# A change to a kernel

A Trainium2 kernel in raw Bass. Each change is traced through the code before it is run; then its result is given, and at the end why.

## The inputs

From the reference program:

~~~python
D_MODEL = 1024
BATCH = 1
SEQ = 256
DEPTH = 1
N_MEM = 256
D_MIX = D_MODEL
HEAD_DIM = 64
NSA_HEADS = 8
NSA_KV_HEADS = 2
NSA_WIDTH = NSA_HEADS * HEAD_DIM
NSA_KV_WIDTH = NSA_KV_HEADS * HEAD_DIM
CONV_WIDTH = D_MIX - NSA_WIDTH
CONV_K = 3
CMP_LEN = 32
CMP_STRIDE = 16
CMP_HIDDEN = 256
SEL_LEN = 64
N_SEL = 16
WINDOW = 512
Q_BLK = 128
ROPE_THETA = 10000.0
XATTN_HEADS = 4
XATTN_HEAD_DIM = D_MODEL // XATTN_HEADS
N_EXPERTS = 32
TOP_K = 4
D_FF = D_MODEL
SWIGLU_LIMIT = 7.0
SWIGLU_ALPHA = 1.702
MOE_BLK = 128
RMS_EPS = 1e-5
NEG_INF = -1e30
FORCED = 1e30
IN_SIZES = (NSA_WIDTH, NSA_KV_WIDTH, NSA_KV_WIDTH, NSA_KV_WIDTH, NSA_KV_WIDTH, NSA_KV_WIDTH, NSA_KV_WIDTH, 3 * NSA_HEADS, CONV_WIDTH, CONV_WIDTH, CONV_WIDTH)
IN_COLS = NSA_WIDTH + 6 * NSA_KV_WIDTH + 3 * NSA_HEADS + 3 * CONV_WIDTH
kernel_name = 'hymba_nsa_shortconv_moe_block'
~~~

The reference program's inputs, by name, type and shape:

~~~text
x: float32 [1, 256, 1024]
mem: float32 [1, 256, 1024]
positions: int32 [1, 256]
g_mix_norm: float32 [1, 1024]
w_mix_in: float32 [1, 1024, 2840]
cmp_pos_k: float32 [1, 32, 64]
cmp_pos_v: float32 [1, 32, 64]
cmp_w1_k: float32 [1, 2048, 256]
cmp_b1_k: float32 [1, 256]
cmp_w2_k: float32 [1, 256, 64]
cmp_w1_v: float32 [1, 2048, 256]
cmp_b1_v: float32 [1, 256]
cmp_w2_v: float32 [1, 256, 64]
conv_w: float32 [1, 3, 512]
g_nsa_out: float32 [1, 512]
g_conv_out: float32 [1, 512]
w_mix_out: float32 [1, 1024, 1024]
g_xattn_norm: float32 [1, 1024]
g_mem_norm: float32 [1, 1024]
w_xq: float32 [1, 1024, 1024]
w_xkv: float32 [1, 1024, 2048]
w_xo: float32 [1, 1024, 1024]
g_moe_norm: float32 [1, 1024]
w_router: float32 [1, 1024, 32]
b_router: float32 [1, 32]
w_gate_up: float32 [1, 32, 1024, 2048]
b_gate_up: float32 [1, 32, 2048]
w_down: float32 [1, 32, 1024, 1024]
b_down: float32 [1, 32, 1024]
g_final: float32 [1024]
~~~

## The kernel

This version passes the check below. Parts that the changes do not touch are left out, as marked.

~~~python
import math
import numpy as np
import concourse.bass as bass
from concourse import mybir
from contextlib import ExitStack
F32 = mybir.dt.float32
F32R = mybir.dt.float32r
BF16 = mybir.dt.bfloat16
I32 = mybir.dt.int32
ALU = mybir.AluOpType
ACT = mybir.ActivationFunctionType
AX = mybir.AxisListType.X
P = 128
BANK = 512
D = 1024
S = 256
T = S // P
KC = D // P
HD = 64
G, J = 2, 4
# ... lines 21 to 23 left out
CC = CONVW // P
NCMP, CSTR, CLEN, CHID = 15, 16, 32, 256
MC = CLEN * HD // P
XH, XD = 4, 256
E = 32
FF = 1024
# ... lines 30 to 43 left out
def links(eng, default):
    count = {}
    def link(ins, sem=None):
        sem = default if sem is None else sem
        key = id(sem)
        count[key] = count.get(key, 0) + 1
        ins.then_inc(sem, 1)
        eng.wait_ge(sem, count[key])
    return link
def trunk(nc, x, mem, positions, g_mix_norm, w_mix_in, cmp_pos_k, cmp_pos_v, cmp_w1_k, cmp_b1_k,
# ... lines 54 to 57 left out
    with ctx:
        def sb(name, shape, dt=F32):
            return ctx.enter_context(nc.sbuf_tensor(name, shape, dt))
        def sem(name):
            return ctx.enter_context(nc.semaphore(name))
# ... lines 63 to 71 left out
        XM = sb("XM", [P, 4096])
        MK = sb("MK", [P, 2048 + SMALL])
        convT = sb("convT", [P, CC, S])
        A = sb("A", [P, 8192])
        H = sb("H", [P, T, D])
        XMT = sb("XMT", [P, 4096])
        QK = sb("QK", [P, 4096])
        for part, whole in ((QK_p, QK), (R_p, R), (XM_p, XM), (MK_p, MK), (convT_p, convT), (A_p, A), (H_p, H), (XMT_p, XMT)):
            assert nc.lookup_mloc(part).addr == nc.lookup_mloc(whole).addr
        XS_p, MV_p = XM_p[:, 0:2048], XM_p[:, 2048:4096]
        XS = XM[:, 0:2048].rearrange("p (t n) -> p t n", t=T)
# ... lines 83 to 85 left out
        MV = mem_raw
        xtf, mtf = XMT[:, 0:2048], XMT[:, 2048:4096]
        XT = xtf.rearrange("p (k n) -> p k n", k=KC)
        ROW_AT = [(R, R_p, kc * ROWC) for kc in range(6)] + [(R, R_p, 22528), (A, A_p, ROWB * ROWC)]
# ... lines 90 to 98 left out
        def early_sb(shape, dt=F32):
# ... lines 100 to 125 left out
        QA, KA = QK[:, 0:2048], QK[:, 2048:4096]
# ... lines 127 to 132 left out
        qT = QA[:, 1024:2048].rearrange("p (j n) -> p j n", j=J)
# ... lines 134 to 144 left out
        csm = early_sb([P, 16])
# ... lines 146 to 160 left out
        def raw(u):
# ... lines 162 to 202 left out
        mix_hi = [XS_p[:, (1 - part) * 1024:(2 - part) * 1024].rearrange("p (c n) -> p c n", c=4) for part in range(2)]
# ... lines 204 to 213 left out
        P2 = xsf.rearrange("p (t h n) -> p t h n", t=T, h=XH)
        qT2 = QA[:, :].rearrange("p (t c n) -> p t c n", t=T, c=KC)
        oT2 = mtf.rearrange("p (t c n) -> p t c n", t=T, c=KC)
        h_hi = XMT_p[:, 0:2048].rearrange("p (k n) -> p k n", k=KC)
        h_lo = XMT_p[:, 2048:4096].rearrange("p (k n) -> p k n", k=KC)
# ... lines 219 to 228 stand in the diff
        hT_b, selT_b, orow_b = sgm.rearrange("p (c n) -> p c n", c=4), gcl[:, 0:S], hmf
        junk = [A[:, 6144:7168], A[:, 6144:7168]]
        early_junk = convT[:].rearrange("p c n -> p (c n)")
        cvf = convT[:].rearrange("p c n -> p (c n)")
# ... lines 233 to 253 left out
        zer = mkf[:, 1894:1926]
# ... lines 255 to 260 left out
        late = ring[9]
# ... lines 262 to 266 left out
        ps = ctx.enter_context(nc.psum_tensor("ps", [P, 8 * BANK], F32))
        def bank(i, n=1):
            return ps[:, i * BANK:(i + n) * BANK]
# ... lines 270 to 274 left out
                                                      sem("pe_kT"))
        ld_x, ld_mem, ld_prm, ld_misc, ld_pos = [sem(f"ld_x{i}") for i in range(T)], sem("ld_mem"), sem("ld_prm"), sem("ld_misc"), sem("ld_pos")
        ld_row = [sem(f"ld_row{i}") for i in range(5)]
# ... lines 278 to 289 stand in the diff
        pe_prm, dve_prm, dve_eps = sem("pe_prm"), sem("dve_prm"), sem("dve_eps")
        dve_rope = sem("dve_rope")
        act_rows = sem("act_rows")
# ... lines 293 to 305 left out
        dve_sm = sem("dve_sm")
        pe_pv, act_osq = sem("pe_pv"), sem("act_osq")
        pe_ss, act_sst, pe_mo, dve_h1 = sem("pe_ss"), sem("act_sst"), sem("pe_mo"), sem("dve_h1")
# ... lines 309 to 315 stand in the diff
        arrived = [sem(f"arrived{i}") for i in range(RING)]
        freed = sem("freed")
        m_selx, m_selg, m_bsel, m_gath, m_xg = sem("m_selx"), sem("m_selg"), sem("m_bsel"), sem("m_gath"), sem("m_xg")
# ... lines 319 to 330 left out
        x_v = x.rearrange("o (t p) n -> p (o t) n", p=P)
        mem_v = mem.rearrange("o (t p) n -> p (o t) n", p=P)
        out_v = out.rearrange("o (t p) n -> p (o t) n", p=P)
# ... lines 334 to 341 stand in the diff
            return w.rearrange("(k p) n -> p k n", p=P)
        A_EXP, B_EXP = E - 2, E - 1
        def fill_no(k, j):
# ... lines 345 to 359 left out
        with nc.Block() as block:
            @block.sync
            def _(sp):
# ... lines 363 to 368 left out
                sp.dma_start(invf[:], inv_freq.to_broadcast([P, 32])).then_inc(ld_pos, 16)
# ... lines 370 to 405 left out
                for n in range(2):
                    sp.dma_start(w_o2[:, n], chunked(w_xo[0, :, n * BANK:(n + 1) * BANK])).then_inc(ld_o2, 16)
                def fill(e, j, slot):
                    if j < GU_FILLS:
                        src = w_gate_up[0, e, j * 2 * P:(j + 1) * 2 * P, :].rearrange("o (p c) n -> p (o c n)", c=2)
                    else:
                        f = (j - GU_FILLS) * 4 * P
                        src = w_down[0, e, f:f + 4 * P, :].rearrange("o (p c) n -> p (o c n)", c=4)
                    return sp.dma_start(ring[slot], src)
                for n, (k, j) in enumerate(STREAM):
                    if n == FILLS * A_EXP + 2:
                        sp.wait_ge(dve_flg, 1)
                        more = sp.value_load(flg[0:1, 1:2], min_val=0, max_val=1)
                        with sp.If(more > 0):
# ... lines 420 to 423 left out
                                        for i in range(FILLS):
                                            sp.wait_ge(g_freed, r * (E * FILLS) + e * FILLS + i + 1)
                                            fill(bass.ds(e, 1), i, spare_slot(i)).then_inc(g_arr[i % SPARE], 16)
# ... lines 427 to 443 stand in the diff
                        sp.wait_ge(pe_lg, T)
                    if n == 10:
                        sp.wait_ge(pe_cnt, T + 1)
# ... lines 447 to 449 left out
                    if n == FILLS * E - 1:
                        f = (j - GU_FILLS) * 4 * P
                        halves = w_down[0, k:k + 1, f:f + 4 * P, :].rearrange("o (p h c) n -> p h (o c n)", h=2, c=2)
                        sp.dma_start(ring[ring_slot(k, j)][:, 0:2 * D], halves[:, 0]).then_inc(arrived[ring_slot(k, j)], 16)
                        sp.dma_start(ring[ring_slot(k, j)][:, 2 * D:4 * D], halves[:, 1]).then_inc(ld_last, 16)
                    else:
                        fill(slice(k, k + 1), j, ring_slot(k, j)).then_inc(arrived[ring_slot(k, j)], 16)
                sp.wait_ge(freed, FILLS * A_EXP + GU_FILLS + 2)
                sp.dma_start(gfin, g_final.rearrange("(a n) -> a n", a=1).to_broadcast([P, D])).then_inc(ld_end, 16)
                for i in range(2 * T):
                    t, cols = i // 2, slice(i % 2 * BANK, (i % 2 + 1) * BANK)
# ... lines 461 to 464 left out
            def _(pool):
# ... lines 466 to 480 left out
                def weight_low(i):
                    c = MIX_ORDER[i]
                    pool.wait_ge(act_whi, i + 1)
                    nc.gpsimd.tensor_tensor(wo_lo[:, c, :], w_out[:, c, :], wo_hi[:, c, :], ALU.subtract).then_inc(pool_wlo, 1)
                pool.wait_ge(pe_unit, UNITS_X)
                nc.gpsimd.memset(blkf, 0.0).then_inc(pool_cst, 1)
                nc.gpsimd.memset(Pcf, 0.0).then_inc(pool_cst, 1)
                i = 0
                for n in range(T * J):
# ... lines 490 to 500 stand in the diff
                    link(nc.gpsimd.iota(bdiff[part * E:(part + 1) * E], pattern=[[0, SLOTS]], base=0, channel_multiplier=1,
# ... lines 502 to 508 stand in the diff
                                    allow_small_or_imprecise_dtypes=True), pool_moe)
# ... lines 510 to 516 stand in the diff
                def root(t, src, junk):
                    link(nc.scalar.activation(junk, src, ACT.Square, accum_out=ss[:, t:t + 1]))
                    return nc.scalar.activation(rst[:, t:t + 1], ss[:, t:t + 1], ACT.Sqrt, bias=eps[:], scale=1.0 / D)
                act.dma_start(gm_rows[:], g_mix_norm[0].rearrange("(k n) -> k n", n=P)).then_inc(ld_gain, 16)
                act.wait_ge(dve_eps, 1)
                link(nc.scalar.activation(rst[:, 0:1], eps[:], ACT.Sqrt))
                def x_high(b):
# ... lines 524 to 526 left out
                    for a in range(2):
                        c = 2 * b + a
                        nc.scalar.activation(x_hi[:, c, :], bank(3 + 4 * (b % 2))[:, a * S:(a + 1) * S], ACT.Copy,
                                             scale=gmx[:, c:c + 1]).then_inc(act_xhi, 1)
# ... lines 531 to 538 left out
                def unit_high(u):
# ... lines 540 to 551 left out
                    if u >= UNITS:
                        nc.scalar.activation(high(u), raw(u), ACT.Copy, scale=prm[:, R_XA + kc:R_XA + kc + 1]).then_inc(act_uhi, 1)
                    else:
                        nc.scalar.copy(high(u), raw(u)).then_inc(act_uhi, 1)
# ... lines 556 to 574 left out
                act.dma_start(b_rt[:], b_router.to_broadcast([P, E])).then_inc(ld_misc, 16)
# ... lines 576 to 580 left out
                def rows_out(t):
                    pr = bank(4 * t, 3)
                    nc.scalar.copy(kraw[:, t], pr[:, NSA:NSA + 768].rearrange("p (k n) -> p k n", k=3)[:, :, 0:P]).then_inc(act_rows, 1)
                    nc.scalar.activation(vrow[:, t, :, :], pr[:, 640:1408].rearrange("p (k n) -> p k n", k=3)[:, :, 0:P],
                                         ACT.Copy, scale=rst[:, t:t + 1]).then_inc(act_rows, 1)
# ... lines 586 to 599 left out
                for t in range(T):
                    nc.scalar.activation(u_sb[:, t, :], bank(UNIT_BANKS[1][t]), ACT.Copy, scale=rst[:, t:t + 1]).then_inc(act_cb, 1)
                    unit_high(19 + t)
                def mem_high(b):
                    act.wait_ge(pe_xmT, 4 + b + 1)
                    for a in range(2):
                        c = 2 * b + a
                        nc.scalar.activation(m_hi[:, c, :], bank((0, 4, 2, 6)[b])[:, a * S:(a + 1) * S], ACT.Copy,
                                             scale=prm[:, R_MEM + c:R_MEM + c + 1]).then_inc(act_xhi, 1)
                def taps_first(i):
# ... lines 610 to 613 left out
                    nc.scalar.activation(conv_y[:, i, :], uT, ACT.Copy, scale=prm[:, R_CW + 8 + i:R_CW + 8 + i + 1]).then_inc(act_cy, 1)
# ... lines 615 to 628 left out
                for t in range(T):
                    nc.scalar.activation(b_sb[:, t, :], bank(UNIT_BANKS[2][t]), ACT.Copy, scale=rst[:, t:t + 1]).then_inc(act_cb, 1)
                act.wait_ge(pe_cT, 1)
                nc.scalar.copy(qT[:, 0:2, :].rearrange("p a n -> p (a n)"), bank(0)).then_inc(act_qkT, 1)
                nc.scalar.copy(qT[:, 2:4, :].rearrange("p a n -> p (a n)"), bank(4)).then_inc(act_qkT, 1)
                nc.scalar.copy(kT.rearrange("p a n -> p (a n)"), bank(2)).then_inc(act_qkT, 1)
# ... lines 635 to 639 left out
                for c in range(CC):
                    nc.scalar.activation(mix_hi[1][:, c, :], conv_y[:, c, :], ACT.Copy,
                                         scale=prm[:, R_CNV + c:R_CNV + c + 1]).then_inc(act_thi, 1)
                def kv_out(i):
# ... lines 644 to 646 left out
                    nc.scalar.activation(dst[:, t, (q % 2) * BANK:(q % 2 + 1) * BANK], bank(UNIT_BANKS[3 + q][t]), ACT.Copy,
                                         scale=rst[:, 2 + t:3 + t]).then_inc(act_kv, 1)
# ... lines 649 to 666 left out
                def hidden_out():
                    act.wait_ge(pe_hid, 1)
                    nc.scalar.copy(hid, bank(3)[:, 0:CHID]).then_inc(act_hid, 1)
                def hidden_exp():
                    act.wait_ge(dve_hx, 1)
                    nc.scalar.activation(hy, hy, ACT.Exp, scale=-2.0 * 0.7978845608028654).then_inc(act_hs, 1)
# ... lines 673 to 675 left out
                def cmp_out():
                    act.wait_ge(pe_hid, 5)
                    nc.scalar.copy(PTc, bank(3)).then_inc(act_ce, 1)
                def weight_high(i):
# ... lines 680 to 685 left out
                    nc.scalar.copy(wo_hi[:, c, :], w_out[:, c, :]).then_inc(act_whi, 1)
                def o_high(t):
                    act.wait_ge(pe_pv, t + 1)
                    o = bank(7 if t == 0 else 3).rearrange("p (j n) -> p j n", j=J)
                    for j in range(J):
                        nc.scalar.activation(mix_hi[0][:, j, t * P:(t + 1) * P], o[:, j, :], ACT.Copy,
                                             scale=prm[:, R_NSA + j:R_NSA + j + 1]).then_inc(act_thi, 1)
# ... lines 693 to 725 left out
                nc.scalar.activation(gsr[:, 0:2], bank(3)[:, 0:2], ACT.Sqrt, bias=eps[:], scale=1.0 / CONVW).then_inc(act_sst, 1)
# ... lines 727 to 734 left out
                nc.scalar.activation(gsr[:, 2:4], bank(2)[:, 0:2], ACT.Sqrt, bias=eps[:], scale=1.0 / NSA).then_inc(act_sst, 1)
                def second(what, t, b, dst, scale=None):
                    act.wait_ge(pe_two, TWO[what, t])
                    nc.scalar.activation(dst, bank(b), ACT.Copy, scale=1.0 if scale is None else scale).then_inc(act_two, 1)
                def split_high(what, t, dst):
                    act.wait_ge(pe_two, TWO[what, t])
                    for h in range(2):
                        nc.scalar.copy(dst[:, 4 * h:4 * h + 4, :], bank(4 * t + h).rearrange("p (c n) -> p c n", c=4)).then_inc(act_sp, 1)
                def second_gain(what, t, row):
                    act.wait_ge(pe_two, TWO[what, t])
                    for c in range(4, KC):
                        ins = nc.scalar.activation(XT[:, c, t * P:(t + 1) * P], bank(4 * t + 1)[:, (c - 4) * P:(c - 3) * P],
                                                   ACT.Copy, scale=prm[:, row + c:row + c + 1])
                    ins.then_inc(act_two, 1)
                def last_half(x, t):
                    return x[:, t, 4:8, :].rearrange("p c n -> p (c n)")
                for u in range(UNITS + 4, UNITS + 8):
                    unit_high(u)
                for t in range(T):
                    act.wait_ge(dve_h1, T + t + 1)
                    root(t, H[:, t, :], sq_junk[t]).then_inc(act_rt, 1)
                    split_high("h1T", t, h_hi[:, :, t * P:(t + 1) * P])
# ... lines 757 to 760 left out
                second("q", 0, 3, XS[:, 0, BANK:D], rst[:, 0:1])
                second("qT", 0, 1, last_half(qT2, 0))
                act.wait_ge(dve_rt, 2)
                second("q", 1, 7, XS[:, 1, BANK:D], rst[:, 1:2])
                def exps2(t):
                    act.wait_ge(dve_m2, t + 1)
                    act.wait_ge(pe_two, TWO["qT", t])
                    for h in range(XH):
                        nc.scalar.activation(P2[:, t, h, :], bank(4 * t + 2, 2)[:, h * S:(h + 1) * S], ACT.Exp,
# ... lines 770 to 795 stand in the diff
                    root(t, H[:, t, :], junk[t]).then_inc(act_rt, 1)
                    if t == 0:
                        second_gain("h2T", t, R_MOE)
# ... lines 799 to 802 left out
                nc.scalar.copy(hmf, bank(X_BANK)).then_inc(m_xr, 1)
                def expert(k):
                    act.wait_ge(m_gcl, k + 1)
                    nc.scalar.activation(sgm, gcl, ACT.Sigmoid, scale=ALPHA).then_inc(m_sg, 1)
                    if k + 1 < E:
                        act.wait_ge(m_gath, k + 2)
                        nc.scalar.copy(hmf, bank(X_BANK)).then_inc(m_xr, 1)
                    act.wait_ge(m_tr, k + 1)
                    nc.scalar.copy(hmf, bank(O_BANK)).then_inc(m_hT, 1)
                    act.wait_ge(freed, FILLS * (k + 1))
                    nc.scalar.copy(orow, bank(O_BANK)).then_inc(m_o, 1)
# ... lines 814 to 817 left out
                with act.If(more > 0):
                    with act.Fori(0, ROUNDS - 1) as r:
                        on = act.value_load(flg[0:1, bass.ds(r + 1, 1)], min_val=0, max_val=1)
                        with act.If(on > 0):
                            with act.Fori(0, E) as e:
                                act.wait_ge(g_gath, r * (2 * E) + e * 2 + 1)
                                nc.scalar.copy(hmf, bank(X_BANK)).then_inc(g_sg, 1)
                                act.wait_ge(g_gcl, r * E + e + 1)
                                nc.scalar.activation(sgm, gcl, ACT.Sigmoid, scale=ALPHA).then_inc(g_sg, 1)
                                act.wait_ge(g_tr, r * E + e + 1)
                                nc.scalar.copy(hmf, bank(O_BANK)).then_inc(g_hT, 1)
                                act.wait_ge(g_freed, r * (E * FILLS) + e * FILLS + FILLS + SPARE)
                                nc.scalar.copy(orow, bank(O_BANK)).then_inc(g_o, 1)
                act.wait_ge(m_gcl, A_EXP + 1)
                nc.scalar.activation(sgm, gcl, ACT.Sigmoid, scale=ALPHA).then_inc(m_sg, 1)
                act.wait_ge(m_gath, B_EXP + 1)
                nc.scalar.copy(hmf, bank(X_BANK)).then_inc(m_xr, 1)
                act.wait_ge(m_tr, A_EXP + 1)
                nc.scalar.copy(hmf, bank(O_BANK)).then_inc(m_hT, 1)
                act.wait_ge(m_gcl, B_EXP + 1)
                nc.scalar.activation(sgm, gcl, ACT.Sigmoid, scale=ALPHA).then_inc(m_sg, 1)
                link(nc.scalar.activation(rst[:, 2:3], eps[:], ACT.Sqrt))
                act.wait_ge(m_tr, B_EXP + 1)
                nc.scalar.copy(sgm, bank(X_BANK)).then_inc(m_hT, 1)
                act.wait_ge(freed, DN_A)
                nc.scalar.copy(orow, bank(O_BANK)).then_inc(m_o, 1)
                act.wait_ge(freed, FILLS * E)
                nc.scalar.copy(orow_b, bank(U_BANK)).then_inc(m_o, 1)
# ... lines 846 to 851 left out
            def _(dve):
# ... lines 853 to 857 left out
                def x_low(b, half=range(2)):
                    for a in half:
                        c = 2 * b + a
                        dve.wait_ge(act_xhi, 2 * b + 2)
                        V.scalar_tensor_tensor(x_lo[:, c, :], bank(3 + 4 * (b % 2))[:, a * S:(a + 1) * S], gmx[:, c:c + 1],
                                               x_hi[:, c, :], ALU.mult, ALU.subtract).then_inc(dve_xlo, 1)
                def row_low(kc, cols=range(3)):
                    base, part, at = ROW_AT[kc]
                    for n in cols:
                        w = min(BANK, ROWC - n * BANK)
                        dve.wait_ge(act_rhi, 3 * kc + n + 1)
                        V.tensor_tensor(part[:, at + n * BANK:at + n * BANK + w], base[:, at + n * BANK:at + n * BANK + w],
                                        row_hi[kc % ROWB][:, n * BANK:n * BANK + w], ALU.subtract).then_inc(dve_rlo, 1)
                def unit_low(u):
                    dve.wait_ge(act_uhi, u + 1)
                    if u >= UNITS:
                        V.scalar_tensor_tensor(low(u), raw(u), prm[:, R_XA + u % KC:R_XA + u % KC + 1], high(u),
                                               ALU.mult, ALU.subtract).then_inc(dve_ulo, 1)
                    else:
                        V.tensor_tensor(low(u), raw(u), high(u), ALU.subtract).then_inc(dve_ulo, 1)
# ... lines 878 to 921 left out
                def rope(a1, a2, o1, o2, t, n, shape, sem_last):
# ... lines 923 to 994 left out
                def blocks(v):
                    dve.wait_ge(pool_cst, 6)
                    dve.wait_ge(pe_cT, v + 2)
                    for i in range(2):
                        rows = bank(6 - 2 * v)[i * HD:(i + 1) * HD, :].rearrange("p (g c m i) -> p g c m i", g=G, m=8, i=2)
                        for mh in range(2):
                            for g in range(G):
                                V.tensor_tensor(
                                    blk[i * HD:(i + 1) * HD, v, 8 * mh:8 * mh + 8, g * NCMP:(g + 1) * NCMP].rearrange("p m c -> p c m"),
                                    rows[:, g, mh:mh + NCMP, :, i],
                                    prm[i * HD:(i + 1) * HD, R_POS + 16 * v + 8 * mh:R_POS + 16 * v + 8 * mh + 8
                                        ].unsqueeze(1).to_broadcast([HD, NCMP, 8]), ALU.add).then_inc(dve_blk, 1)
# ... lines 1007 to 1068 left out
                def o_low(t):
                    o = bank(7 if t == 0 else 3).rearrange("p (j n) -> p j n", j=J)
                    for j in range(J):
                        dve.wait_ge(act_thi, CC + J * t + J)
                        V.scalar_tensor_tensor(mix_lo[0][:, j, t * P:(t + 1) * P], o[:, j, :], prm[:, R_NSA + j:R_NSA + j + 1],
                                               mix_hi[0][:, j, t * P:(t + 1) * P], ALU.mult, ALU.subtract).then_inc(dve_tlo, 1)
# ... lines 1075 to 1138 left out
                def gain_rows(what, t, row, n):
                    dve.wait_ge(pe_two, TWO[what, t + n])
                    V.tensor_tensor(XT[:, 4 * n:4 * n + 4, t * P:(t + 1) * P], bank(4 * t + n).rearrange("p (c n) -> p c n", c=4),
                                    prm[:, row + 4 * n:row + 4 * n + 4].unsqueeze(2).to_broadcast([P, 4, P]), ALU.mult
                                    ).then_inc(dve_two, 1)
                def first(what, t, b, dst):
                    dve.wait_ge(pe_two, TWO[what, t])
                    V.tensor_copy(dst, bank(b)).then_inc(dve_two, 1)
# ... lines 1147 to 1149 left out
                def first_half(x, t):
                    return x[:, t, 0:4, :].rearrange("p c n -> p (c n)")
                def split_low(what, t, high, low):
                    for h in range(2):
                        dve.wait_ge(act_sp, SPLIT[what, t] + h + 1)
                        V.tensor_tensor(low[:, 4 * h:4 * h + 4, :], bank(4 * t + h).rearrange("p (c n) -> p c n", c=4),
                                        high[:, 4 * h:4 * h + 4, :], ALU.subtract).then_inc(dve_sp, 1)
                def q_rows(t):
                    dve.wait_ge(pe_two, TWO["q", t])
                    V.tensor_scalar(XS[:, t, 0:BANK], bank(4 * t + 2), rst[:, t:t + 1], None, ALU.mult).then_inc(dve_two, 1)
                def max2(t):
                    dve.wait_ge(pe_s2, t + 1)
                    c = slice(XH * t, XH * (t + 1))
                    link(V.tensor_reduce(cnm[:, c], bank(4 * t + 2, 2).rearrange("p (h n) -> p h n", h=XH), AX, ALU.max,
                                         negate=True))
                    link(V.tensor_scalar(cnm[:, c], cnm[:, c], XD ** -0.5, None, ALU.mult), dve_m2)
                for t in range(T):
# ... lines 1167 to 1174 left out
                    split_low("h1T", t, h_hi[:, :, t * P:(t + 1) * P], h_lo[:, :, t * P:(t + 1) * P])
                    reciprocal_root(t, 0)
                    for u in range(*((UNITS + 8, UNITS + 12), (UNITS + 14, UNITS + 16))[t]):
                        unit_low(u)
                q_rows(0)
                first("qT", 0, 0, first_half(qT2, 0))
# ... lines 1181 to 1202 stand in the diff
                    link(V.tensor_tensor(hn, hn, bank(4 * t + 2 + n), ALU.add), dve_h2)
                def top_four(t):
                    dve.wait_ge(pe_lg, t + 1)
                    link(V.scalar_tensor_tensor(lg[:, t, :], bank(4 * t + 2)[:, 0:E], rst[:, t:t + 1], b_rt[:], ALU.mult, ALU.add))
# ... lines 1207 to 1210 left out
                    V.tensor_tensor_scan(cum[:, t, :], eq[:, t, :], zer, -4.0, ALU.add, ALU.add)
# ... lines 1212 to 1217 left out
                gain_rows("h2T", 0, R_MOE, 0)
                reciprocal_root(0, 1)
                token_rows(1, 0)
                gain_rows("h2T", 1, R_MOE, 0)
                token_rows(1, 1)
                gain_rows("h2T", 1, R_MOE, 1)
                dve.wait_ge(pool_moe, 9)
# ... lines 1225 to 1268 left out
                def expert(k):
# ... lines 1270 to 1283 left out
                    if k + 2 < E:
                        for ins in build_selx(selx, col(k + 2)):
                            ins.then_inc(m_selx, 1)
                    if k + 1 < E:
                        for ins in build_selg(selg, col(k + 1), col(k + 1)):
                            ins.then_inc(m_selg, 1)
# ... lines 1290 to 1294 left out
                with dve.If(more > 0):
# ... lines 1296 to 1300 left out
                    with dve.Fori(0, ROUNDS - 1) as r:
                        on = dve.value_load(flg[0:1, bass.ds(r + 1, 1)], min_val=0, max_val=1)
                        with dve.If(on > 0):
                            with dve.Fori(0, E) as e:
                                dve.wait_ge(g_y, r * E + e + 1)
                                for ins in build_selx(g_selx, bass.ds(r * E + e + E, 1)):
                                    ins.then_inc(g_sel, 1)
                                for ins in build_selg(g_selg, bass.ds(r * E + e + E, 1), bass.ds(e, 1)):
                                    ins.then_inc(g_sel, 1)
# ... lines 1310 to 1341 left out
                for ins in build_selg(selg, col(B_EXP), col(B_EXP)):
                    ins.then_inc(m_selg, 1)
# ... lines 1344 to 1347 left out
                dve.wait_ge(ld_end, 16)
# ... lines 1349 to 1356 left out
            def _(pe):
                mm = nc.tensor.matmul
# ... lines 1359 to 1377 left out
                def rows(kc):
                    pe.wait_ge(dve_xlo, kc + 1)
                    _, part, at = ROW_AT[kc]
# ... lines 1381 to 1566 left out
                def pv(t):
# ... lines 1568 to 1665 left out
                def eight_transposes(what, t, src):
                    for c in range(KC):
                        last = tr(bank(4 * t + c // 4)[:, (c % 4) * P:(c % 4 + 1) * P], src[:, c * P:(c + 1) * P])
                    last.then_inc(pe_two, 1)
                def ready(what, t):
                    pe.wait_ge(dve_two, EVICT[what, t])
                    pe.wait_ge(act_two, EVICT[what, t])
                def query_rows(t, n):
                    for c in range(KC):
                        u = UNITS + n * KC + c
                        if c % 4 == 0:
                            pe.wait_ge(dve_sp, SPLIT["h1T", t] + c // 4 + 1)
# ... lines 1678 to 1695 left out
                eight_transposes("h1T", 1, H[:, 1, :])
                query_rows(0, 1).then_inc(pe_two, 1)
                query_rows(1, 0)
                ready("q", 0)
                eight_transposes("qT", 0, XS[:, 0, :])
                query_rows(1, 1).then_inc(pe_two, 1)
                def scores2(t, heads):
                    ready("qT", t)
                    for h in heads:
                        for c in range(2):
                            last = mm(bank(4 * t + 2, 2)[:, h * S:(h + 1) * S], qT2[:, t, 2 * h + c, :], KT[:, 2 * h + c, :],
                                      start=(c == 0), stop=(c == 1))
                    return last
                scores2(0, (0, 1))
                ready("q", 1)
                eight_transposes("qT", 1, XS[:, 1, :])
# ... lines 1712 to 1741 stand in the diff
                pe.wait_ge(dve_h2, 2)
                eight_transposes("h2T", 0, H[:, 0, :])
                def router(t, chunks):
                    for kc in chunks:
                        last = mm(bank(4 * t + 2)[:, 0:E], XT[:, kc, t * P:(t + 1) * P], w_rt[:, kc, :],
                                  start=(kc == 0), stop=(kc == KC - 1))
                    return last
                def four_transposes(n, src):
                    for c in range(4 * n, 4 * n + 4):
                        last = tr(bank(4 + n)[:, (c % 4) * P:(c % 4 + 1) * P], src[:, c * P:(c + 1) * P])
                    last.then_inc(pe_two, 1)
# ... lines 1753 to 1756 left out
                ready("h2T", 0)
# ... lines 1758 to 1765 left out
                pe.wait_ge(dve_two, EVICT["h2T", 1])
                router(1, range(4))
                pe.wait_ge(dve_two, EVICT["h2T", 2])
# ... lines 1769 to 1771 left out
                pe.wait_ge(pool_moe, 9)
                mm(bank(3)[:, 0:E], tri, gt[:, 0, :], start=True, stop=True).then_inc(pe_cnt, 1)
                mm(bank(7)[:, 0:E], ones[:, 0:1].to_broadcast([P, P]), gt[:, 0, :], start=True, stop=False)
                pe.wait_ge(dve_g, 2)
                mm(bank(7)[:, 0:E], tri, gt[:, 1, :], start=False, stop=True).then_inc(pe_cnt, 1)
# ... lines 1777 to 1804 left out
                def down(i, w, o=O_BANK, h=hTm, part=range(4)):
                    for c in part:
                        for s in range(2):
                            last = mm(bank(o)[s * SLOTS:(s + 1) * SLOTS, :], h[:, c, i * SLOTS:(i + 1) * SLOTS],
                                      w[:, c * D + s * BANK:c * D + (s + 1) * BANK], start=False,
# ... lines 1810 to 1820 left out
                def scatter(t, selT=selT, orow=orow):
                    for s in range(2):
                        last = mm(bank(Y_BANK + 2 * t + s), selT[s * SLOTS:(s + 1) * SLOTS, t * P:(t + 1) * P],
                                  orow[s * SLOTS:(s + 1) * SLOTS, :], start=False, stop=False, skip_group_check=True)
                    return last
                keep_warm(2)
                pe.wait_ge(m_selx, T)
# ... lines 1828 to 1834 stand in the diff
                        pe.wait_ge(m_sTc, k)
                    bias(G_BANK, 0, bsel)
                    pe.wait_ge(m_xg, k + 1)
                    bias(U_BANK, FF, bsel)
                    for j in range(GU_FILLS):
                        pe.wait_ge(arrived[ring_slot(k, j)], ring_at(k, j))
                        gate_up(j, xgT, ring[ring_slot(k, j)]).then_inc(freed, 1)
# ... lines 1842 to 1862 left out
                    bias(O_BANK, 2 * FF, bsel).then_inc(m_bias, 1)
                    for i in range(FILLS - GU_FILLS):
                        j = GU_FILLS + i
                        pe.wait_ge(arrived[ring_slot(k, j)], ring_at(k, j))
                        down(i, ring[ring_slot(k, j)]).then_inc(freed, 1)
# ... lines 1868 to 1874 left out
                with pe.If(more > 0):
                    with pe.Fori(0, ROUNDS - 1) as r:
                        on = pe.value_load(flg[0:1, bass.ds(r + 1, 1)], min_val=0, max_val=1)
                        with pe.If(on > 0):
                            with pe.Fori(0, E) as e:
# ... lines 1880 to 1887 left out
                                for j in range(GU_FILLS):
                                    pe.wait_ge(g_arr[j % SPARE], r * (32 * E) + e * 32 + 16 * (j // SPARE + 1))
                                    gate_up(j, g_xgT, ring[spare_slot(j)]).then_inc(g_freed, 1)
# ... lines 1891 to 1895 left out
                                for i in range(FILLS - GU_FILLS):
                                    j = GU_FILLS + i
                                    pe.wait_ge(g_arr[j % SPARE], r * (32 * E) + e * 32 + 16 * (j // SPARE + 1))
                                    down(i, ring[spare_slot(j)]).then_inc(g_freed, 1)
# ... lines 1900 to 1903 left out
                    mm(bank(G_BANK)[:, 0:P], ident[:], ident[:], start=True, stop=True).then_inc(g_done, 1)
                def gate_up_all(k):
# ... lines 1906 to 1910 left out
                    for j in range(GU_FILLS):
                        pe.wait_ge(arrived[ring_slot(k, j)], ring_at(k, j))
                        gate_up(j, xgT, ring[ring_slot(k, j)]).then_inc(freed, 1)
# ... lines 1914 to 1928 left out
                bias(O_BANK, 2 * FF, bsel).then_inc(m_bias, 1)
# ... lines 1930 to 1935 left out
                bias(U_BANK, 2 * FF, bsel).then_inc(m_bias, 1)
# ... lines 1937 to 1969 left out
~~~

## The check

Each version is built for the chip and then run in the instruction-level simulator with its race detector on. The run must end, and the outputs must be finite and agree with the reference within bounds. A version can fail by a data race, a semaphore race, a deadlock, NaN or inf, wrong values, a read of memory that it has not written, or a refusal by the build. The simulator fills memory that was never written with NaN and refuses most reads of bytes that still belong to an earlier tile. The race detector takes semaphore waits and drains, with what follows from them, as order. Queue order serves between TensorE's matmuls and transposes, except in the row-tile case below; on another engine it does not order a compute instruction's write after an earlier compute instruction's read, whatever the distance. It also counts as data races, when nothing orders them, two engines on one PSUM bank and 32-partition quadrant, reads included; two matmuls from different row tiles of one tiling mode into one bank and quadrant; and two Pool instructions in which different Q7 cores both read or both write the same 16 partitions, the cores being counted from each operand's start partition. A wait on an engine's compute instruction covers its earlier compute instructions. Most reads of SBUF or PSUM bytes last written under another tensor's name are refused, padding included.

## Change 1, to the kernel above

~~~diff
--- before.py
+++ after.py
@@ -219,10 +219,10 @@
         sq_junk = [QK[:, 2048 + t * D:2048 + (t + 1) * D] for t in range(T)]
         P2T = xtf.rearrange("p (t h m n) -> p t h m n", t=T, h=XH, m=2)
         R_slot = [R[:, f * 4096:(f + 1) * 4096] for f in range(6)]
-        ring = [R_slot[0], R_slot[2], R_slot[1], R_slot[3], QK[:, :], XM[:, :], R_slot[4], A[:, 0:4096], R_slot[5], XMT[:, :],
+        ring = [R_slot[0], R_slot[2], R_slot[1], R_slot[3], A[:, 0:4096], QK[:, :], XM[:, :], R_slot[4], R_slot[5], XMT[:, :],
                 MK[:, MOE_KEEP:MOE_KEEP + 4096]]
         BW = 2 * FF + D
-        b_raw = A[0:96, 0:BW]
+        b_raw = [A[0:96, 5632:5632 + 2 * FF], convT[0:96].rearrange("p c n -> p (c n)")]
         b_prt = A[0:96, 4096:4096 + BW // 2].bitcast(BF16)
         gcl, ucl, sgm, hmf, orow = (A[:, 5632 + 512 * i:6144 + 512 * i] for i in range(5))
         hTm = hmf.rearrange("p (c n) -> p c n", c=4)
@@ -278,12 +278,13 @@
         ld_cnv = [sem(f"ld_cnv{i}") for i in range(3)]
         ld_c1, ld_out, ld_xv, ld_xk, ld_q2, ld_o2 = (sem("ld_c1"), sem("ld_out"), sem("ld_xv"),
                                                             sem("ld_xk"), sem("ld_q2"), sem("ld_o2"))
-        ld_bias, ld_end, ld_gain = sem("ld_bias"), sem("ld_end"), sem("ld_gain")
+        ld_end, ld_gain = sem("ld_end"), sem("ld_gain")
+        ld_bias = [sem("ld_bias0"), sem("ld_bias1")]
         ld_last, g_done = sem("ld_last"), sem("g_done")
         pool_seq = sem("pool_seq")
         pool_cst = sem("pool_cst")
         pool_moe = sem("pool_moe")
-        act_part, pool_res = sem("act_part"), sem("pool_res")
+        pool_bias = sem("pool_bias")
         dve_seq, act_seq = sem("dve_seq"), sem("act_seq")
         act_sqrt = sem("act_sqrt")
         dve_rstd = sem("dve_rstd")
@@ -309,7 +310,7 @@
         pe_two, dve_two, act_two = sem("pe_two"), sem("dve_two"), sem("act_two")
         act_sp, dve_sp = sem("act_sp"), sem("dve_sp")
         act_rt, dve_rt = sem("act_rt"), sem("dve_rt")
-        pe_s2, dve_m2, act_e2, dve_sum2 = sem("pe_s2"), sem("dve_m2"), sem("act_e2"), sem("dve_sum2")
+        pe_s2, dve_m2, act_e2, dve_p2 = sem("pe_s2"), sem("dve_m2"), sem("act_e2"), sem("dve_p2")
         pe_xo, dve_h2 = sem("pe_xo"), sem("dve_h2")
         pe_lg, dve_ng, act_gx, dve_g, pe_cnt, dve_flg = (sem("pe_lg"), sem("dve_ng"), sem("act_gx"), sem("dve_g"),
                                                         sem("pe_cnt"), sem("dve_flg"))
@@ -334,8 +335,8 @@
         ROW_GROUP = [(0, 1), (1, 1), (2, 2), (2, 2), (3, 2), (3, 2), (4, 2), (4, 2)]
         CNV_GROUP = [(0, 2), (0, 2), (1, 3), (1, 3), (1, 3), (2, 3), (2, 3), (2, 3)]
         TWO = {x: n + 1 for n, x in enumerate([
-            ("h1T", 0), ("h1T", 1), ("q", 0), ("qT", 0), ("q", 1), ("qT", 1), ("pT", 0), ("pv", 0),
-            ("pT", 1), ("oT", 0), ("pv", 1), ("oT", 1), ("h2T", 0), ("h2T", 1), ("h2T", 2)])}
+            ("h1T", 0), ("h1T", 1), ("q", 0), ("qT", 0), ("q", 1), ("qT", 1), ("pT", 0), ("oT", 0),
+            ("pT", 1), ("oT", 1), ("h2T", 0), ("h2T", 1), ("h2T", 2)])}
         EVICT = {x: n + 1 for n, x in enumerate(x for x in TWO if x[0] != "h1T")}
         SPLIT = {("h1T", 0): 0, ("h1T", 1): 2}
         def chunked(w):
@@ -427,17 +428,15 @@
                             sp.wait_ge(g_done, 1)
                     if n == 2:
                         sp.wait_ge(pe_two, TWO["q", 1])
-                        for part in range(3):
-                            sp.dma_start(b_raw[part * E:(part + 1) * E, 0:2 * FF], b_gate_up[0]).then_inc(ld_bias, 16)
-                            sp.dma_start(b_raw[part * E:(part + 1) * E, 2 * FF:BW], b_down[0]).then_inc(ld_bias, 16)
-                    if n == 4:
+                        for i, src in enumerate((b_gate_up, b_down)):
+                            for part in range(3):
+                                sp.dma_start(b_raw[i][part * E:(part + 1) * E, :], src[0]).then_inc(ld_bias[i], 16)
+                    if n == 5:
                         sp.wait_ge(pe_s2, T)
-                    if n == 5:
-                        sp.wait_ge(pe_two, TWO["oT", 1])
                     if n == 6:
+                        sp.wait_ge(pe_two, TWO["pT", 1])
+                    if n == 7:
                         sp.wait_ge(pe_xo, 3)
-                    if n == 7:
-                        sp.wait_ge(act_part, 3)
                     if n == 8:
                         sp.wait_ge(pe_xo, 4)
                     if n == 9:
@@ -490,11 +489,18 @@
                     for _ in MIX_AT.get(n, []):
                         weight_low(i)
                         i += 1
-                def bias_rest(n):
-                    pool.wait_ge(act_part, 3 - n)
-                    link(nc.gpsimd.tensor_tensor(b_raw[0:n * E], b_raw[0:n * E], b_prt[0:n * E], ALU.subtract), pool_res)
-                bias_rest(2)
-                pool.wait_ge(pe_two, TWO["pv", 1])
+                def bias_parts(i):
+                    raw = b_raw[i]
+                    prt = b_prt[:, 2 * FF * i:2 * FF * i + raw.shape[1]]
+                    pool.wait_ge(ld_bias[i], 16 * 3)
+                    link(nc.gpsimd.tensor_copy(prt, raw))
+                    for n in (2, 1):
+                        link(nc.gpsimd.tensor_tensor(raw[0:n * E], raw[0:n * E], prt[0:n * E], ALU.subtract))
+                        link(nc.gpsimd.tensor_copy(prt[0:n * E], raw[0:n * E]))
+                bias_parts(0)
+                bias_parts(1)
+                nc.gpsimd.memset(zer, 0.0).then_inc(pool_bias, 1)
+                pool.wait_ge(pe_two, TWO["oT", 1])
                 link(nc.gpsimd.iota(iot.rearrange("p (s n) -> p s n", s=2), pattern=[[0, 2], [1, SLOTS]], base=0,
                                     channel_multiplier=0, allow_small_or_imprecise_dtypes=True), pool_moe)
                 for part in range(3):
@@ -502,7 +508,6 @@
                                         allow_small_or_imprecise_dtypes=True), pool_moe)
                 link(nc.gpsimd.iota(lead, pattern=[[1, E]], base=0, channel_multiplier=0,
                                     allow_small_or_imprecise_dtypes=True), pool_moe)
-                link(nc.gpsimd.memset(zer, 0.0), pool_moe)
                 link(nc.gpsimd.iota(rank, pattern=[[1, SLOTS]], base=1, channel_multiplier=0,
                                     allow_small_or_imprecise_dtypes=True), pool_moe)
                 link(nc.gpsimd.iota(koff, pattern=[[-SLOTS, ROUNDS]], base=-1, channel_multiplier=0,
@@ -510,7 +515,6 @@
                 link(nc.gpsimd.memset(tri, 0.0))
                 link(nc.gpsimd.affine_select(out=tri, in_=tri, compare_op=ALU.is_ge, fill=1.0, base=0,
                                              pattern=[[-1, P]], channel_multiplier=1), pool_moe)
-                bias_rest(1)
             @block.scalar
             def _(act):
                 link = links(act, act_seq)
@@ -770,26 +774,13 @@
                                              bias=cnm[:, XH * t + h:XH * t + h + 1], scale=XD ** -0.5,
                                              accum_out=csm[:, XH * t + h:XH * t + h + 1]).then_inc(act_e2, 1)
                 second("qT", 1, 5, last_half(qT2, 1))
-                def pv_second(t):
-                    act.wait_ge(pe_two, TWO["pv", t])
-                    act.wait_ge(dve_sum2, t + 1)
-                    for h in (2, 3):
-                        ins = nc.scalar.activation(XS[:, t, h * XD:(h + 1) * XD], bank(4 * t + 3)[:, (h - 2) * XD:(h - 1) * XD],
-                                                   ACT.Copy, scale=csm[:, XH * t + h:XH * t + h + 1])
-                    ins.then_inc(act_two, 1)
                 exps2(0)
                 second("pT", 0, 1, P2T[:, 0, 2:4].rearrange("p h m n -> p (h m n)"))
                 exps2(1)
-                pv_second(0)
+                second("oT", 0, 3, last_half(oT2, 0))
                 second("pT", 1, 5, P2T[:, 1, 2:4].rearrange("p h m n -> p (h m n)"))
-                second("oT", 0, 1, last_half(oT2, 0))
-                act.wait_ge(ld_bias, 16 * 6)
-                nc.scalar.copy(b_prt, b_raw).then_inc(act_part, 1)
-                pv_second(1)
-                second("oT", 1, 5, last_half(oT2, 1))
-                for n in (2, 1):
-                    act.wait_ge(pool_res, 3 - n)
-                    nc.scalar.copy(b_prt[0:n * E], b_raw[0:n * E]).then_inc(act_part, 1)
+                second("oT", 1, 7, last_half(oT2, 1))
+                act.wait_ge(pool_bias, 1)
                 for t in range(T):
                     act.wait_ge(dve_h2, 2 * t + 2)
                     act.wait_ge(pe_two, TWO["oT", t])
@@ -1181,22 +1172,19 @@
                 q_rows(1)
                 first("qT", 1, 4, first_half(qT2, 1))
                 max2(0)
-                def pv_first(t):
-                    dve.wait_ge(act_e2, XH * (t + 1))
-                    c = slice(XH * t, XH * (t + 1))
-                    link(V.reciprocal(csm[:, c], csm[:, c]), dve_sum2)
-                    dve.wait_ge(pe_two, TWO["pv", t])
-                    V.tensor_tensor(XS[:, t, 0:BANK].rearrange("p (h n) -> p h n", h=2),
-                                    bank(4 * t + 2).rearrange("p (h n) -> p h n", h=2),
-                                    csm[:, XH * t:XH * t + 2].unsqueeze(2).to_broadcast([P, 2, XD]), ALU.mult
-                                    ).then_inc(dve_two, 1)
+                def p_weigh2(t):
+                    for h in range(XH):
+                        c = XH * t + h
+                        dve.wait_ge(act_e2, c + 1)
+                        link(V.reciprocal(csm[:, c:c + 1], csm[:, c:c + 1]))
+                        V.tensor_scalar(P2[:, t, h, :], P2[:, t, h, :], csm[:, c:c + 1], None, ALU.mult).then_inc(dve_p2, 1)
+                p_weigh2(0)
                 first("pT", 0, 0, P2T[:, 0, 0:2].rearrange("p h m n -> p (h m n)"))
                 max2(1)
-                pv_first(0)
+                p_weigh2(1)
+                first("oT", 0, 2, first_half(oT2, 0))
                 first("pT", 1, 4, P2T[:, 1, 0:2].rearrange("p h m n -> p (h m n)"))
-                first("oT", 0, 0, first_half(oT2, 0))
-                pv_first(1)
-                first("oT", 1, 4, first_half(oT2, 1))
+                first("oT", 1, 6, first_half(oT2, 1))
                 def token_rows(t, n):
                     dve.wait_ge(pe_xo, 2 * t + n + 1)
                     hn = H[:, t, n * BANK:(n + 1) * BANK]
@@ -1712,30 +1700,26 @@
                 scores2(0, (2, 3)).then_inc(pe_s2, 1)
                 scores2(1, range(XH)).then_inc(pe_s2, 1)
                 def p2_transposes(t):
-                    pe.wait_ge(act_e2, XH * (t + 1))
                     for h in range(XH):
+                        pe.wait_ge(dve_p2, XH * t + h + 1)
                         for m in range(2):
                             c = 2 * h + m
                             last = tr(bank(4 * t + c // 4)[:, (c % 4) * P:(c % 4 + 1) * P], P2[:, t, h, m * P:(m + 1) * P])
                     last.then_inc(pe_two, 1)
                 def pv2(t):
                     ready("pT", t)
-                    for h in range(XH):
+                    for c in range(KC):
                         for m in range(2):
-                            last = mm(bank(4 * t + 2, 2)[:, h * XD:(h + 1) * XD], P2T[:, t, h, m, :],
-                                      MV[:, m, h * XD:(h + 1) * XD], start=(m == 0), stop=(m == 1))
+                            last = mm(bank(4 * t + 2, 2)[:, c * P:(c + 1) * P], MV[:, m, c * P:(c + 1) * P],
+                                      P2T[:, t, c // 2, m, :], start=(m == 0), stop=(m == 1))
                     last.then_inc(pe_two, 1)
                 p2_transposes(0)
                 pv2(0)
                 p2_transposes(1)
-                ready("pv", 0)
-                eight_transposes("oT", 0, XS[:, 0, :])
-                pv2(1)
                 pe.wait_ge(ld_o2, 32)
                 ready("oT", 0)
                 half_rows(0, 0, ot(0), wo).then_inc(pe_xo, 1)
-                ready("pv", 1)
-                eight_transposes("oT", 1, XS[:, 1, :])
+                pv2(1)
                 half_rows(0, 1, ot(0), wo).then_inc(pe_xo, 1)
                 ready("oT", 1)
                 half_rows(1, 0, ot(1), wo).then_inc(pe_xo, 1)
@@ -1828,7 +1812,7 @@
                 gather(selx).then_inc(m_gath, 1)
                 pe.wait_ge(m_xr, 1)
                 gather_transposes().then_inc(m_xT, 1)
-                pe.wait_ge(act_part, 3)
+                pe.wait_ge(pool_bias, 1)
                 def expert(k):
                     pe.wait_ge(m_bsel, k + 1)
                     if k >= 1:
~~~

### Trace

1. Inventory, in diff order.
   - `ring`: `A[:, 0:4096]` moves to slot 4; QK, XM and `R_slot[4]` move to 5, 6 and 7.
   - `b_raw` becomes two views, in A and in convT.
   - Semaphores: `ld_bias` becomes a pair, `act_part` and `pool_res` give way to `pool_bias`, and `dve_sum2` to `dve_p2`.
   - `TWO` loses its two "pv" entries.
   - SP: bias DMAs and the waits at n = 4 to 7 change.
   - Pool: `bias_rest` becomes `bias_parts`; `zer` moves ahead of the iotas and increments `pool_bias`.
   - ACT and DVE: `pv_second` and `pv_first` go, `p_weigh2` comes, and "oT" is evicted from banks 2, 3, 6 and 7.
   - PE: `pv2` produces the transposed output directly, the XS transposes go, and `pool_bias` replaces `act_part`.

2. Bias shapes. `BW = 2 * FF + D` = 3072. `b_raw[0]` is A columns 5632 to 7680, 96 rows of 2048; `b_raw[1]` is convT flattened, 4 × 256 = 1024 columns. `b_prt` is A columns 4096 to 5632 seen as 3072 bf16 elements. The slices are 0:2048 for i = 0 and 2048:3072 for i = 1. Widths agree and the A regions are disjoint from ring slot 4, which ends at 4096. All operands are SBUF, so Pool may touch them.

3. Bias semaphores. Each `ld_bias[i]` gets three DMAs of 16, so 48, and `pool.wait_ge(ld_bias[i], 16 * 3)` needs the full 48. No partial count can meet it. Each Pool step goes through `link`, which waits on its own increment before the next, so the cores are ordered between copy and subtract. The last memset increments `pool_bias` after all of it. ACT's `junk` is A columns 6144:7168, inside `b_raw[0]`; `act.wait_ge(pool_bias, 1)` stands before `root(t, H[:, t, :], junk[t])`, which closes that overlap. PE also waits for `pool_bias` before its bias matmuls.

4. Second attention counts. `TWO` now gives q0 = 3, qT0 = 4, q1 = 5, qT1 = 6, pT0 = 7, oT0 = 8, pT1 = 9, oT1 = 10, h2T from 11. PE increments `pe_two` in `p2_transposes(0)`, `pv2(0)`, `p2_transposes(1)`, `pv2(1)`: 7, 8, 9, 10, matching. `EVICT` gives pT0 = 5, oT0 = 6, pT1 = 7, oT1 = 8. DVE issues `first` for pT0, oT0, pT1, oT1; ACT issues `second` in the same order. Both agree with `ready`.

5. Does the weighing deadlock with ACT or race with PE? For t = 0, DVE waits `act_e2` ≥ 1 to 4, reciprocates through `link`, scales P2 and increments `dve_p2` to 4; PE waits h + 1 before each pair of transposes. For t = 1 the values are 5 to 8. `exps2(1)` on ACT waits for `max2(1)`, which DVE issues after `first("pT", 0, ...)`; that needs `pe_two` 7, which PE reaches from `dve_p2` = 4. No cycle there.

6. Banks for `pv2`. Chunk c goes to `bank(4t+2, 2)` columns c·128, so c = 0 to 3 in bank 2 and 4 to 7 in bank 3 for t = 0. The exponentials had read these banks, and PE is behind `dve_p2` = 4, which is behind `act_e2` = 4. DVE's maximum precedes the exponentials by `dve_m2`. Then `half_rows(0, 0, ...)` follows `ready("oT", 0)`, after both evictions. Groups run one after the other, each c closing with m = 1. The stationary operand is `MV[:, m, c * P:(c + 1) * P]`, 128 × 128, and the moving one P2T of head c // 2; the result is the transposed output in chunk order. This closes.

7. The XM fill. At n = 6 SP waits `TWO["pT", 1]` = 9, which ends the reads of P2 in XS. `pv2(1)`, which signals 10, still reads `MV = mem_raw`. Does `mem_raw` lie in XM columns 2048:4096? `XS_p, MV_p = XM_p[...]` suggests it, but the defining lines are left out. If so, the DMA into XM races with `pv2(1)`. It stays a possible fault, not established.

8. The QK fill at n = 5 waits `pe_s2` = T, which follows the last score matmuls on qT2; DVE's and ACT's writes of qT2 precede those. The A fill at n = 4 has only the n = 2 wait `TWO["q", 1]` in print, and earlier users of A lie partly in omitted lines, so nothing printed convicts it.

9. Now `pool_moe`. The `link` helper adds one per instruction given that semaphore. Before the change: `iot` 1; `bdiff` for part 0, 1, 2 gives 2, 3, 4; `lead` 5; `zer` 6; `rank` 7; `koff` 8; `tri` memset goes to the default semaphore; the `affine_select` on `tri` gives 9. The consumers are `dve.wait_ge(pool_moe, 9)` and `pe.wait_ge(pool_moe, 9)`, the latter directly before `mm(bank(3)[:, 0:E], tri, ...)`. So 9 meant the last item.

10. After the change `zer` increments `pool_bias` and no longer `pool_moe`. The run is `iot` 1, `bdiff` 2 to 4, `lead` 5, `rank` 6, `koff` 7, `tri` 8. Do the two consumers drop to 8? Both stand outside every hunk and still ask for 9.

11. Could an unprinted Pool instruction supply the ninth? Lines 466 to 480 are left out and unchanged. An increment there would have made the old total 10 and let PE read `tri` at 9 before the `affine_select` finished, contrary to a passing version. Everything after `bias_parts` on Pool is in print. The count therefore stops at 8.

12. Consequence. Pool passes its own links at 1 through 8 and ends. DVE stops at `pool_moe` ≥ 9 before the work that follows it, and PE, which asks for the same value before counting, cannot get past that wait either. `pe_cnt` never rises, so SP at n = 10 waits for `pe_cnt` = T + 1 too. No later instruction can release them, since no other printed line increments `pool_moe`.

13. Weighing. The semaphore shortfall is met on every schedule. The XM overlap of step 7 would come earlier if `mem_raw` is in XM, but that placement is unprinted. The forecast is that the run halts with DVE waiting for a ninth `pool_moe` increment and PE unable to go on to its counting.

Verdict before the run: it deadlocks (chance of passing: 3 in 100).

### Result

The version failed with a data race.

~~~text
RaceCondition: Single-core race (core 0)
WRITE(MK) without proper synchronization with prior op READ(MK) which is PE instruction #1053, but this WRITE is only synchronized with PE instructions through #975.
Prior Instruction I-4357 :  PE Matmult out=[dt.float32@ps_set+3840:[[4096, 128], [1, 128]]] in=[dt.float32@XMT_set+1920:[[4096, 128], [1, 128]], dt.float32@MK_set+1792:[[4808, 128], [1, 128]]] start_tensor_calc=False stop_tensor_calc=True tile_size=(128, 128) tile_position=(0, 0) 
Current Instruction I-672 :  PL Memset wait:S[pool_seq]>=14 out=[dt.float32@MK_set+1894:[[4808, 128], [1, 32]]] mode=Const constant=0  update:S[pool_bias]++1
~~~

## Trying a fix

The current instruction is Pool's memset of `zer`, MK columns 1894:1926. The prior one is PE's `pv2(1)` matmul with c = 6, m = 1: output 3840 is bank 6 plus 768, and its stationary operand is MK 1792:1920, which is `MV` at 1024 + 768. They share columns 1894:1920; c = 7 reads the rest of `zer`. The change lifted the memset above `pool.wait_ge(pe_two, TWO["oT", 1])`, and the bias work before it orders nothing after `pv2(1)`. The memset must follow that wait. Its old place with `pool_moe` also restores the ninth increment, whose loss steps 9 to 12 found. `pool_bias` then needs another carrier: the final copies in `bias_parts`, two per call, four in all, so ACT and PE must wait for 4.

~~~diff
--- before.py
+++ after.py
@@ -497,8 +497,7 @@
                     for n in (2, 1):
                         link(nc.gpsimd.tensor_tensor(raw[0:n * E], raw[0:n * E], prt[0:n * E], ALU.subtract))
-                        link(nc.gpsimd.tensor_copy(prt[0:n * E], raw[0:n * E]))
+                        link(nc.gpsimd.tensor_copy(prt[0:n * E], raw[0:n * E]), pool_bias)
                 bias_parts(0)
                 bias_parts(1)
-                nc.gpsimd.memset(zer, 0.0).then_inc(pool_bias, 1)
                 pool.wait_ge(pe_two, TWO["oT", 1])
                 link(nc.gpsimd.iota(iot.rearrange("p (s n) -> p s n", s=2), pattern=[[0, 2], [1, SLOTS]], base=0,
@@ -509,4 +508,5 @@
                 link(nc.gpsimd.iota(lead, pattern=[[1, E]], base=0, channel_multiplier=0,
                                     allow_small_or_imprecise_dtypes=True), pool_moe)
+                link(nc.gpsimd.memset(zer, 0.0), pool_moe)
                 link(nc.gpsimd.iota(rank, pattern=[[1, SLOTS]], base=1, channel_multiplier=0,
                                     allow_small_or_imprecise_dtypes=True), pool_moe)
@@ -781,5 +781,5 @@
                 second("pT", 1, 5, P2T[:, 1, 2:4].rearrange("p h m n -> p (h m n)"))
                 second("oT", 1, 7, last_half(oT2, 1))
-                act.wait_ge(pool_bias, 1)
+                act.wait_ge(pool_bias, 4)
                 for t in range(T):
                     act.wait_ge(dve_h2, 2 * t + 2)
@@ -1813,5 +1813,5 @@
                 pe.wait_ge(m_xr, 1)
                 gather_transposes().then_inc(m_xT, 1)
-                pe.wait_ge(pool_bias, 1)
+                pe.wait_ge(pool_bias, 4)
                 def expert(k):
                     pe.wait_ge(m_bsel, k + 1)
~~~

The memset now waits for `pe_two` 10, which ends every `pv2` read of `MV`, and `pool_moe` reaches 9 again for DVE and PE. `pool_bias` reaches exactly 4 after the last bias copy, and nothing in the bias work waits for ACT or PE work behind those waits. The remaining risk is a fault hidden so far: the early fill of `A[:, 0:4096]`, or a bias region in A or convT with an unprinted earlier user. A pass is likely. Chance of passing: 85 in 100.

The patched version passed the check.

The run confirms that the race is gone and that no hang or wrong value remains in the simulator; the patched version was not run on a chip. The patch cures the fault: `zer` is written behind `TWO["oT", 1]`, as the other MoE constants are. It gives up only the early memset. No run tested the ninth `pool_moe` increment alone, so that half rests on the count.

## Why change 1 failed

The rule, from the check, is that only semaphore waits and drains, with what follows from them, order a Pool write after a PE read. Before the change, Pool's wait on `TWO["pv", 1]`, the last MV read, gave that order. A chip would be exposed too: the Trainium skill's architecture overview says the engines run independently unless a semaphore orders them, so zeros could reach `pv2`. For the second fault: a wait above the total of all increments never ends.

The trace in hindsight. Step 1 saw that `zer` moved ahead of the iotas, but no later step asked which bytes it writes or who still reads them. Step 10 treated the move only as a lost `pool_moe` increment. Printed pointers were `zer = mkf[:, 1894:1926]`, MK's size of `2048 + SMALL`, whose 2048 equals the 2 × 1024 memory columns, and the old wait on `TWO["pv", 1]`, whose replacement on `TWO["oT", 1]` the memset now precedes.

Step 7 guessed XM from `MV_p`, although `MV = mem_raw` is a different name; the matmul in the message reads MK, so that suspicion falls, and with it what step 13 says of XM.

Steps 9 to 12 recount correctly: eight `pool_moe` increments against waits for 9. That is a second fault, likely a hang, and no run showed it because the race was reported first. The patched version lacks it, since the memset again increments `pool_moe`.

To carry over. When a change moves a write ahead of a wait on the same engine, find which bytes it writes and whether that wait ordered it after another engine's reads or writes of them. A semaphore miscount found on the moved line does not finish the examination of that line.
